# A change to a kernel

A Trainium2 kernel in Tile for eight cores. Each change is traced through the code before it is run; then its result is given, and at the end why.

## The inputs

From the reference program:

~~~python
D_MODEL = 1024
BATCH = 1
SEQ = 2048
DEPTH = 2
N_A_LAYERS = DEPTH // 2
N_B_LAYERS = DEPTH - N_A_LAYERS
GLA_HEADS = 4
GLA_KEY_DIM = D_MODEL // 2
GLA_VAL_DIM = D_MODEL
GLA_HEAD_K = GLA_KEY_DIM // GLA_HEADS
GLA_HEAD_V = GLA_VAL_DIM // GLA_HEADS
GLA_GATE_RANK = 16
GLA_GATE_NORMALIZER = 16.0
GLA_CHUNK = 64
GLA_SPLITS = [GLA_KEY_DIM, 2 * GLA_KEY_DIM, 2 * GLA_KEY_DIM + GLA_VAL_DIM, 2 * GLA_KEY_DIM + 2 * GLA_VAL_DIM]
GLA_IN_DIM = 2 * GLA_KEY_DIM + 2 * GLA_VAL_DIM + GLA_GATE_RANK
SB_HEADS = 16
SB_HEAD_DIM = D_MODEL // SB_HEADS
SB_WIDTH = SB_HEADS * SB_HEAD_DIM
SB_QBLOCK = 128
RMS_EPS = 1e-6
kernel_name = 'yoco_gla_stickbreaking_adaln'
_first_inputs = setup_float32
_narrow_inputs = setup_float32
~~~

The reference program's inputs, by name, type and shape, before any split over the cores:

~~~text
x: bfloat16 [1, 2048, 1024]
c: bfloat16 [1, 1024]
norm_gain: bfloat16 [2, 1024]
w_ada: bfloat16 [2, 1024, 3072]
b_ada: bfloat16 [2, 3072]
gla_w_in: bfloat16 [1, 1024, 3088]
gla_w_gk2: bfloat16 [1, 16, 512]
gla_b_gk: bfloat16 [1, 512]
gla_o_gain: bfloat16 [1, 256]
gla_w_out: bfloat16 [1, 1024, 1024]
kv_gain: bfloat16 [1024]
kv_w_ada: bfloat16 [1024, 2048]
kv_b_ada: bfloat16 [2048]
w_kv: bfloat16 [1024, 2048]
sb_w_in: bfloat16 [1, 1024, 2048]
sb_w_out: bfloat16 [1, 1024, 1024]
final_gain: bfloat16 [1024]
~~~

## The kernel

This version passes the check below.

~~~python
from concourse import mybir
import concourse.bass as bass
F = mybir.ActivationFunctionType
fp32 = mybir.dt.float32
bf = mybir.dt.bfloat16
ALU = mybir.AluOpType
G = [list(range(8))]
EPS = 1e-6
NEG = -30000.0
ALL = ("core_a", "core_b", "hbm")
SYNC = mybir.DependencyInfo(mybir.DependencyClass.Sync, mybir.DependencyReason.DATA)
NOSYNC = mybir.DependencyInfo(mybir.DependencyClass.NoSync, mybir.DependencyReason.DATA)
def input_shard_spec():
    return {
        "x": (None, ALL, None),
        "w_ada": (None, None, ALL),
        "b_ada": (None, ALL),
        "kv_w_ada": (None, ALL),
        "kv_b_ada": (ALL,),
    }
class Queue:
    def __init__(self, tc, eng):
        self.tc, self.eng, self.last = tc, eng, None
    def link(self, ins):
        if self.last is not None:
            self.tc.add_manual_dep(ins, self.last.name, NOSYNC, reason="engine order")
        self.last = ins
    def __getattr__(self, name):
        f = getattr(self.eng, name)
        def call(*a, **k):
            r = f(*a, **k)
            self.link(r.ins)
            return r
        return call
def kernel(tc, ins, outs):
    nc = tc.nc
    out = outs[0]
    pid = nc.sync.partition_id()
    x1_dram = nc.dram_tensor("x1_all", [2048, 1024], bf)
    V, A, PE, L = Queue(tc, nc.vector), Queue(tc, nc.scalar), Queue(tc, nc.tensor), Queue(tc, nc.gpsimd)
    mm = PE.matmul
    cm = []
    def enter(c):
        cm.append(c)
        return c.__enter__()
    P = enter(tc.sbuf_pool(name="persist", bufs=1))
    PA = enter(tc.psum_pool(name="psa", bufs=2))
    PB = enter(tc.psum_pool(name="psb", bufs=3))
    PO = enter(tc.psum_pool(name="pso", bufs=1))
    def psa(shape, dt=fp32):
        return PA.tile(shape, dt, tag="a", name="a")
    def psb(shape, dt=fp32):
        return PB.tile(shape, dt, tag="b", name="b")
    class Exchange:
        def __init__(self, shared, sems):
            self.c = tc.collective(replica_groups=G, shared_outs=shared, sems=sems)
            self.cc = self.c.__enter__()
            for i in self.cc.barrier_signals:
                L.link(i)
            self.sent = []
        def send(self, dst, src, sem=0, **k):
            self.sent.append((self.cc.sems[sem], self.cc.remote_dma_broadcast_einops(dst, src, remote_sem=self.cc.sems[sem], **k), dst))
            L.link(self.cc.last_trigger.ins)
            return self
        def close(self):
            for s, inc, dst in self.sent:
                self.cc.wait_inc(s, inc, acquire=[dst])
            self.c.__exit__(None, None, None)
            return self.cc
    def after(dma, cc):
        tc.add_manual_dep(dma.ins, cc.last_trigger.ins.name, SYNC, reason="load behind exchange")
    mhalf = P.tile([128, 1], fp32, name="mhalf")
    V.memset(mhalf[:], -0.5)
    def rstd_of(dst, acc, n):
        V.tensor_scalar(out=dst, in0=acc, scalar1=1.0 / n, scalar2=EPS, op0=ALU.mult, op1=ALU.add)
        L.tensor_tensor(out=dst, in0=dst, in1=mhalf[:].to_broadcast([128, dst.shape[-1]]), op=ALU.pow)
    wkvqg = {n: P.tile([128, 8, 128], bf, name=f"w_{n}") for n in "kvqg"}
    ws = {n: P.tile([128, 8, 128], bf, name=f"ws_{n}") for n in "kqgv"}
    wo2 = P.tile([128, 8, 1024], bf, name="wo2")
    fgain = {2: P.tile([128, 512], bf, name="fgain2"), 4: P.tile([128, 256], bf, name="fgain4")}
    gbc1 = P.tile([128, 1024], bf, name="gbc1")
    mods = P.tile([128, 64], fp32, name="mods")
    x1n = P.tile([128, 2, 1024], bf, name="x1n")
    bias = P.tile([128, 4], fp32, name="bias")
    bv = P.tile([1, 128], bf, name="bv")
    ones1 = P.tile([1, 128], bf, name="ones1")
    ident = P.tile([128, 128], bf, name="ident")
    negm = P.tile([128, 128], bf, name="negm")
    pair = {2: P.tile([128, 128], fp32, name="pair2"), 4: P.tile([128, 128], fp32, name="pair4")}
    with tc.sbuf_pool(name="s1", bufs=1) as S:
        pka = S.tile([34, 128], bf, name="pka")
        pkb = S.tile([12, 128], bf, name="pkb")
        wa = [S.tile([128, 8, 384], bf, name="wa0", tag="W1"), S.tile([128, 8, 384], bf, name="wa1", tag="W1"),
              S.tile([128, 8, 256], bf, name="wa2")]
        xt = S.tile([128, 2, 1024], bf, name="xt")
        q2 = nc.scalar
        q2.dma_start(out=pka[26:34, :], in_=ins["c"].rearrange("b (k p) -> (b k) p", p=128))
        q2.dma_start(out=pka[0:16, :], in_=ins["norm_gain"].rearrange("l (k p) -> (l k) p", p=128))
        nc.sync.dma_start(out=wa[0][:], in_=ins["w_ada"][0].rearrange("(k p) n -> p k n", p=128))
        q2.dma_start(out=pka[20:26, :], in_=ins["b_ada"].rearrange("l (k p) -> (l k) p", p=128))
        q2.dma_start(out=pka[16:20, :], in_=ins["gla_b_gk"].rearrange("l (k p) -> (l k) p", p=128))
        nc.sync.dma_start(out=xt[:], in_=ins["x"][0].rearrange("(j p) d -> p j d", p=128))
        win = ins["gla_w_in"][0].rearrange("(k p) n -> p k n", p=128)
        wgk = S.tile([128, 8, 16], bf, name="wgk")
        nc.sync.dma_start(out=wgk[:], in_=win[:, :, 3072:3088])
        wgk2 = S.tile([16, 512], bf, name="wgk2")
        nc.sync.dma_start(out=wgk2[:], in_=ins["gla_w_gk2"][0])
        wik = S.tile([128, 8, 512], bf, name="wik")
        nc.sync.dma_start(out=wik[:], in_=win[:, :, 512:1024])
        q2.dma_start(out=pkb[0:8, :], in_=ins["kv_gain"].rearrange("(k p) -> k p", p=128))
        q2.dma_start(out=pkb[8:10, :], in_=ins["gla_o_gain"].rearrange("l (k p) -> (l k) p", p=128))
        q2.dma_start(out=pkb[10:12, :], in_=ins["kv_b_ada"].rearrange("(k p) -> k p", p=128))
        sc = S.tile([128, 8], bf, name="sc")
        A.activation(out=sc[:, 0:1], in_=mhalf[:], func=F.Silu)
        wz = S.tile([128, 512], bf, name="wz")
        V.memset(wz[:], 0.0)
        V.memset(ones1[:], 1.0)
        L.memset(ident[:], 0.0)
        L.affine_select(out=ident[:], in_=ident[:], pattern=[[-1, 128]], compare_op=ALU.not_equal,
                        fill=1.0, base=0, channel_multiplier=1)
        rmask = S.tile([128, 16, 64], fp32, name="rmask", tag="F3")
        L.memset(rmask[:], 1.0)
        L.memset(rmask[:, :, 0:1], 0.0)
        rmask2 = S.tile([128, 4, 4], fp32, name="rmask2")
        L.memset(rmask2[:], 1.0)
        L.memset(rmask2[:, :, 0:1], 0.0)
        snd = S.tile([128, 8, 130], bf, name="snd")
        V.memset(snd[:], 0.0)
        pf = S.tile([128, 8, 128], fp32, name="pf")
        V.memset(pf[:, 0, :], 0.0)
        def warm(n):
            wp_ = psa([128, 1024])
            for i in range(n):
                mm(wp_[:, 0:512], wz[:, 0:128], wz[:], start=True, stop=True)
        warm(8)
        adag = S.tile([128, 8, 3], fp32, name="adag0")
        ex = Exchange([adag[:]], 1)
        acc0 = S.tile([128, 2], fp32, name="acc0")
        sqx = S.tile([128, 2, 1024], bf, name="sqx", tag="B1")
        rs0 = S.tile([128, 2], fp32, name="rs0")
        xn = S.tile([128, 2, 1024], bf, name="xn", tag="B2")
        V.scalar_tensor_tensor(out=sqx[:, 1, :], in0=xt[:, 1, :], scalar=1.0, in1=xt[:, 1, :], op0=ALU.mult, op1=ALU.mult,
                               accum_out=acc0[:, 1:2])
        A.activation(out=sqx[:, 0, :], in_=xt[:, 0, :], func=F.Square, accum_out=acc0[:, 0:1])
        pkaT = psb([128, 34], bf)
        PE.transpose(pkaT[:], pka[:], ident[0:34, 0:34])
        pkf = P.tile([128, 34], fp32, name="pkf")
        V.tensor_copy(out=pkf[:], in_=pkaT[:])
        A.activation(out=sc[:], in_=pkf[:, 26:34], func=F.Silu)
        rstd_of(rs0[:], acc0[:], 1024.0)
        def ada(adal, js, parts):
            adap = psb([128, len(js)])
            for i, j in enumerate(js):
                w, jj = (wa[0], j) if j < 3 else (wa[1], j - 3) if j < 6 else (wa[2], j - 6)
                for k in range(8):
                    mm(adap[:, i:i + 1], w[:, k, 128 * jj:128 * jj + 128], sc[:, k:k + 1], start=(k == 0), stop=(k == 7))
            i = 0
            for b in parts:
                n = b.shape[-1]
                V.tensor_tensor(out=adal[:, i:i + n], in0=adap[:, i:i + n], in1=b, op=ALU.add)
                i += n
        adal0 = S.tile([128, 3], fp32, name="adal0")
        ada(adal0, [0, 1, 2], [pkf[:, 20:23]])
        ex.send(adag[:], adal0[:], repeat="R p f -> S p R f")
        cc = ex.close()
        rcv = S.tile([128, 8, 130], bf, name="rcv")
        ex = Exchange([rcv[:]], 1)
        wiv = P.tile([128, 8, 1024], bf, name="wiv", tag="X0")
        after(nc.sync.dma_start(out=wiv[:], in_=win[:, :, 1024:2048]), cc)
        wiq = S.tile([128, 8, 512], bf, name="wiq")
        after(nc.sync.dma_start(out=wiq[:], in_=win[:, :, 0:512]), cc)
        wig = P.tile([128, 8, 1024], bf, name="wig", tag="X1")
        after(nc.sync.dma_start(out=wig[:], in_=win[:, :, 2048:3072]), cc)
        xTp = [psb([128, 4, 256], bf), psb([128, 4, 256], bf)]
        for j in range(2):
            V.tensor_scalar_mul(xn[:, j, :], xt[:, j, :], rs0[:, j:j + 1])
            for k in range(8):
                PE.transpose(xTp[k // 4][:, k % 4, 128 * j:128 * j + 128], xn[:, j, 128 * k:128 * k + 128], ident[:])
        warm(3)
        pkbT = psb([128, 12], bf)
        PE.transpose(pkbT[:], pkb[:], ident[0:12, 0:12])
        V.tensor_copy(out=mods[:, 0:24].rearrange("p (r j) -> p r j", j=3), in_=adag[:])
        a0 = S.tile([128, 8], fp32, name="a0")
        V.scalar_tensor_tensor(out=a0[:], in0=mods[:, 8:16], scalar=1.0, in1=pkf[:, 0:8], op0=ALU.add, op1=ALU.mult)
        hT = S.tile([128, 8, 256], bf, name="hT")
        for k in range(4):
            V.tensor_scalar(out=hT[:, k, :], in0=xTp[0][:, k, :], scalar1=a0[:, k:k + 1], scalar2=mods[:, k:k + 1],
                            op0=ALU.mult, op1=ALU.add)
            A.activation(out=hT[:, k + 4, :], in_=xTp[1][:, k, :], func=F.Identity, scale=a0[:, k + 4:k + 5], bias=mods[:, k + 4:k + 5])
        pkg = P.tile([128, 12], fp32, name="pkg")
        V.tensor_copy(out=pkg[:], in_=pkbT[:])
        nbgk = S.tile([128, 4], fp32, name="nbgk")
        V.tensor_scalar_mul(nbgk[:], pkf[:, 16:20], -1.0)
        gmask = S.tile([128, 2, 64], bf, name="gmask")
        L.memset(gmask[:], 1.0)
        gm2 = gmask[:].rearrange("p a b -> p (a b)")
        L.affine_select(out=gm2, in_=gm2, pattern=[[1, 128]], compare_op=ALU.is_ge, fill=0.0, base=0, channel_multiplier=-1)
        scm = S.tile([128, 8, 128], bf, name="scm")
        L.memset(scm[64:128, :, 0:64], 0.0)
        identf = S.tile([128, 128], fp32, name="identf")
        L.tensor_copy(out=identf[:], in_=ident[:])
        L.memset(negm[:], NEG)
        L.affine_select(out=negm[:], in_=negm[:], pattern=[[-1, 128]], compare_op=ALU.is_ge, fill=0.0, base=0, channel_multiplier=1)
        for n in (2, 4):
            L.memset(pair[n][:], 0.0)
            for base in range(128 // n - 128, 128, 128 // n):
                L.affine_select(out=pair[n][:], in_=pair[n][:], pattern=[[-1, 128]], compare_op=ALU.not_equal,
                                fill=1.0 / 1024, base=base, channel_multiplier=1)
        fl = lambda t: t[:].rearrange("p a b -> p (a b)")
        fl4 = lambda t: t[:].rearrange("p a b c -> p (a b c)")
        lr = psb([16, 256])
        for k in range(8):
            mm(lr[:], wgk[:, k, :], hT[:, k, :], start=(k == 0), stop=(k == 7))
        lrs = S.tile([16, 256], bf, name="lrs")
        V.tensor_copy(out=lrs[:], in_=lr[:])
        kp = psa([128, 4, 256])
        gkp = psa([128, 4, 256])
        for h in range(4):
            for k in range(8):
                mm(kp[:, h, :], wik[:, k, 128 * h:128 * h + 128], hT[:, k, :], start=(k == 0), stop=(k == 7))
            if h == 0:
                for hh in range(4):
                    mm(gkp[:, hh, :], wgk2[:, 128 * hh:128 * hh + 128], lrs[:], start=True, stop=True)
        spg = S.tile([128, 4, 256], fp32, name="spg", tag="F1")
        for h in range(4):
            A.activation(out=spg[:, h, :], in_=gkp[:, h, :], func=F.Softplus, scale=-1.0, bias=nbgk[:, h:h + 1])
        tick = S.tile([128, 1], fp32, name="tick")
        A.activation(out=tick[:], in_=spg[:, 3, 255:256], func=F.Exp, scale=-1.0)
        bs = S.tile([128, 16, 64], fp32, name="bs")
        V.tensor_tensor_scan(out=fl(bs), data0=fl(rmask), data1=fl(spg), initial=0.0, op0=ALU.mult, op1=ALU.add)
        bl = S.tile([128, 4, 4], fp32, name="bl")
        V.tensor_copy(out=fl(bl), in_=bs[:, :, 63])
        df = S.tile([128, 16, 64], fp32, name="df", tag="F2")
        V.tensor_tensor(out=df[:], in0=fl(bl).unsqueeze(2).to_broadcast([128, 16, 64]), in1=bs[:], op=ALU.subtract)
        ci = S.tile([128, 4, 4], fp32, name="ci")
        V.tensor_tensor_scan(out=fl(ci), data0=fl(rmask2), data1=fl(bl), initial=0.0, op0=ALU.mult, op1=ALU.add)
        ekt = S.tile([128, 4, 4, 64], bf, name="ekt", tag="K2")
        ek = S.tile([128, 4, 4, 64], bf, name="ek")
        eq = S.tile([128, 4, 256], bf, name="eq")
        dec = S.tile([128, 4, 4], fp32, name="dec")
        decP = S.tile([128, 4, 2], fp32, name="decP")
        ec = S.tile([128, 4, 4], fp32, name="ec")
        kT = S.tile([128, 4, 4, 64], bf, name="kT", tag="K1")
        A.copy(fl4(kT), fl(kp))
        A.activation(out=fl4(ekt), in_=fl(df), func=F.Exp, scale=-1.0 / 16)
        A.activation(out=fl(dec), in_=fl(bl), func=F.Exp, scale=-1.0 / 16)
        A.activation(out=fl(ec), in_=fl(ci), func=F.Exp, scale=-1.0 / 16)
        dec2 = dec[:].rearrange("p h (t c) -> p h t c", c=2)
        kmix = S.tile([128, 8, 2, 64], bf, name="kmix")
        kte = S.tile([128, 8, 2, 64], bf, name="kte", tag="K3")
        kT2 = kT[:].rearrange("p h (t c) i -> p (h t) c i", c=2)
        ekt2 = ekt[:].rearrange("p h (t c) i -> p (h t) c i", c=2)
        V.tensor_tensor(out=kmix[:, :, 0, :], in0=kT2[:, :, 0, :], in1=ekt2[:, :, 0, :], op=ALU.mult)
        V.tensor_tensor(out=kte[:, :, 1, :], in0=kT2[:, :, 1, :], in1=ekt2[:, :, 1, :], op=ALU.mult)
        V.tensor_tensor(out=kte[:, :, 0, :], in0=kmix[:, :, 0, :],
                        in1=dec2[:, :, :, 1].rearrange("p h t -> p (h t)").unsqueeze(2).to_broadcast([128, 8, 64]), op=ALU.mult)
        V.tensor_tensor(out=decP[:], in0=dec2[:, :, :, 0], in1=dec2[:, :, :, 1], op=ALU.mult)
        V.tensor_copy(out=snd[:, :, 128].rearrange("p (h e) -> p h e", e=2), in_=ec[:, :, 3:4].to_broadcast([128, 4, 2]))
        v = S.tile([128, 2, 1024], bf, name="v")
        ktn = S.tile([128, 8, 128], bf, name="ktn")
        sl = S.tile([128, 4, 256], bf, name="sl")
        def tok_proj(dst, w, tt, n):
            for k in range(8):
                mm(dst, hT[:, k, 128 * tt:128 * tt + 128], w[:, k, 512 * n:512 * n + 512], start=(k == 0), stop=(k == 7))
        def state(tt):
            ip = psa([128, 4, 256])
            for h in range(4):
                mm(ip[:, h, :], ktn[:, 2 * h + tt, :], v[:, tt, 256 * h:256 * h + 256], start=True, stop=True)
            return ip
        vp = psa([128, 1024])
        tok_proj(vp[:, 0:512], wiv, 0, 0)
        tok_proj(vp[:, 512:1024], wiv, 0, 1)
        A.copy(v[:, 0, :], vp[:])
        vp = [psb([128, 512]), psb([128, 512])]
        tok_proj(vp[0][:], wiv, 1, 0)
        A.copy(v[:, 1, 0:512], vp[0][:])
        ktp = psb([128, 8, 128], bf)
        for i in range(8):
            PE.transpose(ktp[:, i, :], kte[:, i, :, :].rearrange("p a b -> p (a b)"), ident[:])
        V.tensor_copy(out=ktn[:], in_=ktp[:])
        tok_proj(vp[1][:], wiv, 1, 1)
        ip = state(0)
        A.copy(fl(sl), fl(ip))
        V.tensor_copy(out=v[:, 1, 512:1024], in_=vp[1][:])
        ip = state(1)
        for h in range(4):
            V.scalar_tensor_tensor(out=snd[:, 2 * h:2 * h + 2, 0:128], in0=sl[:, h, :].rearrange("p (a b) -> p a b", a=2),
                                   scalar=decP[:, h, 1:2], in1=ip[:, h, :].rearrange("p (a b) -> p a b", a=2),
                                   op0=ALU.mult, op1=ALU.add)
        ex.send(rcv[:], snd[:], rearrange="R p S f -> S p R f")
        cc = ex.close()
        sin = S.tile([128, 8, 128], bf, name="sin")
        ex = Exchange([sin[:]], 1)
        after(nc.sync.dma_start(out=wa[1][:], in_=ins["w_ada"][1].rearrange("(k p) n -> p k n", p=128)), cc)
        after(nc.sync.dma_start(out=wa[2][:], in_=ins["kv_w_ada"].rearrange("(k p) n -> p k n", p=128)), cc)
        A.activation(out=fl4(ek), in_=fl(bs), func=F.Exp, scale=1.0 / 16)
        A.activation(out=fl(eq), in_=fl(bs), func=F.Exp, scale=-1.0 / 16)
        ek2 = ek[:].rearrange("p h (t c) i -> p (h t) c i", c=2)
        ke0 = S.tile([128, 8, 64], bf, name="ke0")
        V.tensor_tensor(out=kmix[:, :, 1, :], in0=kT2[:, :, 1, :], in1=ek2[:, :, 1, :], op=ALU.mult)
        V.tensor_tensor(out=ke0[:], in0=kT2[:, :, 0, :], in1=ek2[:, :, 0, :], op=ALU.mult)
        qp = psa([128, 4, 256])
        for h in range(4):
            for k in range(8):
                mm(qp[:, h, :], wiq[:, k, 128 * h:128 * h + 128], hT[:, k, :], start=(k == 0), stop=(k == 7))
        qT = S.tile([128, 4, 256], bf, name="qT")
        gcol0 = S.tile([128, 8, 128], fp32, name="gcol0", tag="F2")
        A.copy(gcol0[:], mods[:, 16:24].unsqueeze(2).to_broadcast([128, 8, 128]))
        A.mul(fl(qT), fl(qp), 128.0 ** -0.5)
        decf = S.tile([128, 8], fp32, name="decf")
        V.tensor_copy(out=decf[:], in_=rcv[:, :, 128])
        for r in range(7):
            V.scalar_tensor_tensor(out=pf[:, r + 1, :], in0=pf[:, r, :], scalar=decf[:, r:r + 1], in1=rcv[:, r, 0:128],
                                   op0=ALU.mult, op1=ALU.add)
        ret = S.tile([128, 8, 128], bf, name="ret", tag="K2")
        V.tensor_copy(out=ret[:], in_=pf[:])
        ex.send(sin[:], ret[:], rearrange="R p S f -> S p R f")
        cc = ex.close()
        adag1 = S.tile([128, 8, 5], fp32, name="adag1")
        ex = Exchange([adag1[:]], 1)
        wout = S.tile([128, 8, 1024], bf, name="wout")
        wo_ = ins["gla_w_out"][0].rearrange("(k p) n -> p k n", p=128)
        for n in range(2):
            after(nc.sync.dma_start(out=wout[:, :, 512 * n:512 * n + 512], in_=wo_[:, :, 512 * n:512 * n + 512]), cc)
        qe = S.tile([128, 8, 2, 64], bf, name="qe")
        V.tensor_tensor(out=fl4(qe), in0=fl(qT), in1=fl(eq), op=ALU.mult)
        qb = S.tile([128, 8, 2, 64], bf, name="qb")
        V.tensor_copy(out=qb[:, :, 0, :], in_=qe[:, :, 0, :])
        V.tensor_tensor(out=qb[:, :, 1, :], in0=qe[:, :, 1, :],
                        in1=dec2[:, :, :, 0].rearrange("p h t -> p (h t)").unsqueeze(2).to_broadcast([128, 8, 64]), op=ALU.mult)
        qs = S.tile([128, 4, 128], bf, name="qs")
        V.tensor_tensor(out=qs[:], in0=qb[:].rearrange("p (h t) c i -> p h t (c i)", t=2)[:, :, 1, :],
                        in1=decP[:, :, 0:1].to_broadcast([128, 4, 128]), op=ALU.mult)
        sg = S.tile([128, 2, 1024], bf, name="sg")
        def gproj(tt):
            gp = psa([128, 1024])
            tok_proj(gp[:, 0:512], wig, tt, 0)
            tok_proj(gp[:, 512:1024], wig, tt, 1)
            A.activation(out=sg[:, tt, :], in_=gp[:], func=F.Silu)
        def columns(dst, gcol):
            gbp = psa([128, 8, 128])
            for k in range(8):
                mm(gbp[:, k, :], gcol[:, k, :], identf[:], start=True, stop=True)
            A.copy(dst[:], fl(gbp))
        gproj(0)
        gbc0 = S.tile([128, 1024], bf, name="gbc0")
        columns(gbc0, gcol0)
        scp = psa([128, 8, 2, 64])
        for i in range(8):
            mm(scp[0:64, i, 0, :], ke0[:, i, :], qe[:, i, 0, :], start=True, stop=True)
            mm(scp[:, i, 1, :], kmix[:, i, :, :].rearrange("p a b -> p (a b)"), qe[:, i, 1, :], start=True, stop=True)
        scm4 = scm[:].rearrange("p a (c i) -> p a c i", c=2)
        V.tensor_tensor(out=scm4[0:64, :, 0, :], in0=scp[0:64, :, 0, :],
                        in1=gmask[0:64, 0, :].unsqueeze(1).to_broadcast([64, 8, 64]), op=ALU.mult)
        V.tensor_tensor(out=scm4[:, :, 1, :], in0=scp[:, :, 1, :],
                        in1=gmask[:, 1, :].unsqueeze(1).to_broadcast([128, 8, 64]), op=ALU.mult)
        adal1 = S.tile([128, 5], fp32, name="adal1")
        ada(adal1, [3, 4, 5, 6, 7], [pkf[:, 23:26], pkg[:, 10:12]])
        ex.send(adag1[:], adal1[:], repeat="R p f -> S p R f")
        cc = ex.close()
        wkv = ins["w_kv"].rearrange("(k p) n -> p k n", p=128)
        wsb = ins["sb_w_in"][0].rearrange("(k p) n -> p k n", p=128)
        after(nc.sync.dma_start(out=wkvqg["k"][:], in_=wkv[:, :, bass.ds(pid * 128, 128)]), cc)
        after(nc.sync.dma_start(out=wkvqg["q"][:], in_=wsb[:, :, bass.ds(pid * 128, 128)]), cc)
        after(nc.sync.dma_start(out=wkvqg["v"][:], in_=wkv[:, :, bass.ds(pid * 128 + 1024, 128)]), cc)
        after(nc.sync.dma_start(out=wkvqg["g"][:], in_=wsb[:, :, bass.ds(pid * 128 + 1024, 128)]), cc)
        after(nc.sync.dma_start(out=wo2[:], in_=ins["sb_w_out"][0].rearrange("(k p) n -> p k n", p=128)), cc)
        fg = ins["final_gain"]
        for n in (2, 4):
            R, cw = 128 // n, 1024 // n
            for j in range(n):
                after(nc.sync.dma_start(out=fgain[n][R * j:R * j + R, :], in_=fg[cw * j:cw * j + cw].partition_broadcast(R)), cc)
        sqo = S.tile([128, 2, 1024], bf, name="sqo", tag="B1")
        acco = S.tile([128, 8], fp32, name="acco")
        rso = S.tile([128, 8], fp32, name="rso")
        yn = S.tile([128, 2, 1024], bf, name="yn", tag="B2")
        yT = S.tile([128, 8, 256], bf, name="yT")
        acc1 = S.tile([128, 2, 2], fp32, name="acc1")
        rs1 = S.tile([128, 2], fp32, name="rs1")
        op = {}
        def o_tile(tt):
            op[tt] = psa([128, 1024])
            for h in range(4):
                hs = slice(256 * h, 256 * h + 256)
                sh = sin[:, 2 * h:2 * h + 2, :].rearrange("p a b -> p (a b)")
                mm(op[tt][:, hs], scm[:, 2 * h + tt, :], v[:, tt, hs], start=True, stop=False)
                qbt = qb[:, 2 * h + tt, :, :].rearrange("p a b -> p (a b)")
                if tt:
                    mm(op[tt][:, hs], qbt, sl[:, h, :], start=False, stop=False)
                    mm(op[tt][:, hs], qs[:, h, :], sh, start=False, stop=True)
                else:
                    mm(op[tt][:, hs], qbt, sh, start=False, stop=True)
            for h in range(4):
                hs = slice(256 * h, 256 * h + 256)
                A.activation(out=sqo[:, tt, hs], in_=op[tt][:, hs], func=F.Square, accum_out=acco[:, 4 * tt + h:4 * tt + h + 1])
            a4 = slice(4 * tt, 4 * tt + 4)
            rstd_of(rso[:, a4], acco[:, a4], 256.0)
        def o_norm(tt):
            for h in range(4):
                hs = slice(256 * h, 256 * h + 256)
                V.scalar_tensor_tensor(out=yn[:, tt, hs], in0=op[tt][:, hs], scalar=rso[:, 4 * tt + h:4 * tt + h + 1],
                                       in1=sg[:, tt, hs], op0=ALU.mult, op1=ALU.mult)
        def y_tile(tt):
            ts = slice(128 * tt, 128 * tt + 128)
            for e in range(2):
                yp = psb([128, 4, 128], bf)
                for h in range(4):
                    PE.transpose(yp[:, h, :], yn[:, tt, 256 * h + 128 * e:256 * h + 128 * e + 128], ident[:])
                dst = yT[:].rearrange("p (h e) t -> p h e t", e=2)[:, :, e, ts]
                if e:
                    V.tensor_scalar_mul(dst, yp[:], pkg[:, 9:10])
                else:
                    A.mul(dst, yp[:], pkg[:, 8:9])
        xg = [P.tile([128, 8, 8, 128], bf, name=f"xg{p}", tag=f"X{p}") for p in range(2)]
        xnn = S.tile([128, 2, 1024], bf, name="xnn", tag="B2")
        mix = S.tile([128, 2, 1024], bf, name="mix", tag="F1")
        xn2 = [P.tile([128, 8, 128], bf, name=f"xn2_{p}") for p in range(2)]
        wps = {}
        def w_out(tt, n):
            wps[tt, n] = psb([128, 512])
            for k in range(8):
                mm(wps[tt, n][:], yT[:, k, 128 * tt:128 * tt + 128], wout[:, k, 512 * n:512 * n + 512], start=(k == 0), stop=(k == 7))
        def x1_half(tt, n):
            ns = slice(512 * n, 512 * n + 512)
            V.tensor_tensor(out=mix[:, tt, ns], in0=wps[tt, n][:], in1=gbc0[:, ns], op=ALU.mult)
            V.tensor_tensor(out=x1n[:, tt, ns], in0=mix[:, tt, ns], in1=xt[:, tt, ns], op=ALU.add)
            A.activation(out=sqo[:, tt, ns], in_=x1n[:, tt, ns], func=F.Square, accum_out=acc1[:, tt, n:n + 1])
        def x1_norm(tt):
            V.tensor_tensor(out=rs1[:, tt:tt + 1], in0=acc1[:, tt, 0:1], in1=acc1[:, tt, 1:2], op=ALU.add)
            rstd_of(rs1[:, tt:tt + 1], rs1[:, tt:tt + 1], 1024.0)
            V.tensor_scalar_mul(xnn[:, tt, :], x1n[:, tt, :], rs1[:, tt:tt + 1])
            for e in range(2):
                tp = psb([128, 4, 128], bf)
                for k in range(4):
                    PE.transpose(tp[:, k, :], xnn[:, tt, 512 * e + 128 * k:512 * e + 128 * k + 128], ident[:])
                if e:
                    A.copy(xn2[tt][:, 4:8, :], tp[:])
                else:
                    V.tensor_copy(out=xn2[tt][:, 0:4, :], in_=tp[:])
        akv = S.tile([128, 8], fp32, name="akv")
        aq = S.tile([128, 8], fp32, name="aq")
        shb = S.tile([128, 2, 8], bf, name="shb")
        ex = Exchange([t[:] for t in xg] + [x1_dram[:, :]], 3)
        o_tile(0)
        gproj(1)
        o_norm(0)
        o_tile(1)
        y_tile(0)
        w_out(0, 0)
        o_norm(1)
        x1_half(0, 0)
        w_out(0, 1)
        y_tile(1)
        x1_half(0, 1)
        w_out(1, 0)
        x1_norm(0)
        ex.send(xg[0][:], xn2[0][:], sem=0, repeat="R p k t -> S p R k t")
        x1_half(1, 0)
        w_out(1, 1)
        V.tensor_copy(out=mods[:, 24:48].rearrange("p (r j) -> p r j", j=3), in_=adag1[:, :, 0:3])
        V.tensor_copy(out=mods[:, 48:64].rearrange("p (r j) -> p r j", j=2), in_=adag1[:, :, 3:5])
        V.scalar_tensor_tensor(out=akv[:], in0=mods[:, 56:64], scalar=1.0, in1=pkg[:, 0:8], op0=ALU.add, op1=ALU.mult)
        V.scalar_tensor_tensor(out=aq[:], in0=mods[:, 32:40], scalar=1.0, in1=pkf[:, 8:16], op0=ALU.add, op1=ALU.mult)
        V.tensor_copy(out=shb[:, 0, :], in_=mods[:, 48:56])
        V.tensor_copy(out=shb[:, 1, :], in_=mods[:, 24:32])
        gcol1 = S.tile([128, 8, 128], fp32, name="gcol1", tag="F2")
        A.copy(gcol1[:], mods[:, 40:48].unsqueeze(2).to_broadcast([128, 8, 128]))
        x1_half(1, 1)
        columns(gbc1, gcol1)
        x1_norm(1)
        ex.send(xg[1][:], xn2[1][:], sem=1, repeat="R p k t -> S p R k t")
        ex.send(x1_dram[:, :], x1n[:], sem=2, repeat="R p j d -> S (R j p) d")
        cc = ex.close()
        for k in range(8):
            V.tensor_scalar_mul(ws["k"][:, k, :], wkvqg["k"][:, k, :], akv[:, k:k + 1])
            A.mul(ws["q"][:, k, :], wkvqg["q"][:, k, :], aq[:, k:k + 1])
        L.tensor_tensor(out=ws["g"][:], in0=wkvqg["g"][:], in1=aq[:].unsqueeze(2).to_broadcast([128, 8, 128]), op=ALU.mult)
        for k in range(8):
            V.tensor_scalar_mul(ws["v"][:, k, :], wkvqg["v"][:, k, :], akv[:, k:k + 1])
        bp = psb([128, 4])
        for i, n in enumerate("kqg"):
            for k in range(8):
                mm(bp[:, i:i + 1], wkvqg[n][:, k, :], shb[:, 0 if n == "k" else 1, k:k + 1], start=(k == 0), stop=(k == 7))
        V.tensor_copy(out=bias[:, 0:3], in_=bp[:, 0:3])
        V.tensor_scalar_mul(bias[:, 1:2], bias[:, 1:2], 0.125)
        bvp = psb([1, 128])
        for k in range(8):
            mm(bvp[:], shb[:, 0, k:k + 1], wkvqg["v"][:, k, :], start=(k == 0), stop=(k == 7))
        V.tensor_copy(out=bv[:], in_=bvp[:])
    for k in range(8):
        (V if k < 5 else L).tensor_tensor(out=wo2[:, k, :], in0=wo2[:, k, :], in1=gbc1[:], op=ALU.mult)
    LEAD = 3
    LAG = 3
    with tc.sbuf_pool(name="s2", bufs=1) as S2, tc.sbuf_pool(name="ap", bufs=LEAD + 3) as AP_, tc.sbuf_pool(name="wp", bufs=4) as WP, \
            tc.sbuf_pool(name="fin", bufs=2) as FN:
        zero = S2.tile([128, 1024], fp32, name="zero")
        V.memset(zero[:], 0.0)
        qT1 = S2.tile([128, 8, 2, 128], bf, name="qT1")
        kT1 = S2.tile([128, 8, 2, 128], bf, name="kT1")
        gT1 = S2.tile([128, 8, 2, 128], bf, name="gT1")
        v1 = S2.tile([128, 8, 2, 128], bf, name="v1")
        qf = qT1[:].rearrange("p a b c -> p (a b c)")
        kf = kT1[:].rearrange("p a b c -> p (a b c)")
        gf = gT1[:].rearrange("p a b c -> p (a b c)")
        now = [0]
        late = []
        def defer(f):
            late.append((now[0], f))
        def flush(age):
            while late and late[0][0] <= now[0] - age:
                late.pop(0)[1]()
        pend = []
        def unit(p, rq, names):
            rs = slice(4 * rq, 4 * rq + 4)
            for n in names:
                pr = psb([128, 4, 128])
                if n == "v":
                    for r in range(4):
                        for k in range(8):
                            mm(pr[:, r, :], xg[p][:, 4 * rq + r, k, :], ws["v"][:, k, :], start=(k == 0), stop=False)
                        mm(pr[:, r, :], ones1[:], bv[:], start=False, stop=True)
                        yield
                else:
                    for k in range(8):
                        mm(pr[:], ws[n][:, k, :], xg[p][:, rs, k, :], start=(k == 0), stop=(k == 7))
                        if k % 2:
                            yield
                pend.append((n, p, rs, pr))
        def whole(p, rq, names):
            for n in names:
                list(unit(p, rq, n))
                evac()
        def evac():
            while pend:
                n, p, rs, pr = pend.pop(0)
                if n == "v":
                    A.copy(v1[:, rs, p, :], pr[:])
                elif n == "k":
                    A.activation(out=kT1[:, rs, p, :], in_=pr[:], func=F.Identity, bias=bias[:, 0:1])
                elif n == "q":
                    A.activation(out=qT1[:, rs, p, :], in_=pr[:], func=F.Identity, scale=0.125, bias=bias[:, 1:2])
                else:
                    sgm = FN.tile([128, 4, 128], bf, tag="sgm", name="sgm")
                    gpre = FN.tile([128, 4, 128], bf, tag="gpre", name="gpre")
                    A.activation(out=sgm[:], in_=pr[:], func=F.Sigmoid, bias=bias[:, 2:3])
                    A.activation(out=gpre[:], in_=pr[:], func=F.Identity, bias=bias[:, 2:3])
                    defer(lambda o=gT1[:, rs, p, :], a=gpre, b=sgm: V.tensor_tensor(out=o, in0=a[:], in1=b[:], op=ALU.mult))
        def cuts(T):
            W = 128 * (T + 1)
            e = [W, 0] if T < 8 else [W, 512, 0] if T < 12 else [W, 1024, 0] if T < 15 else [W, 1024, 512, 0]
            return [(T, b, a) for a, b in zip(e, e[1:])]
        steps = [cuts(0) + cuts(1) + cuts(2)] + [[c] for T in range(3, 16) for c in cuts(T)]
        NS = len(steps)
        where = {}
        for s, st in enumerate(steps):
            o = 0
            for j, c in enumerate(st):
                where[c] = (s, o + j, o)
                o += c[2] - c[1]
        groups = [range(0, 4), range(4, 8), range(8, 12), range(12, 14), range(14, 16)]
        of = {T: g for g, ts in enumerate(groups) for T in ts}
        last = [max(s for s, st in enumerate(steps) if st[-1][0] in ts) for ts in groups]
        a_t, w_t, wT_t, og_t, ov_t, orc_t, rows_t, x1r_t, yg_t, edge = {}, {}, {}, {}, {}, {}, {}, {}, {}, {}
        def segs(c):
            T, s0, s1 = c
            return [(c, a, min(a + 512, s1)) for a in range(s0, s1, 512)][::-1]
        def z_seg(c, b0, b1):
            T, s0, s1 = c
            s, ao, _ = where[c]
            W, w = 128 * (T + 1), b1 - b0
            z = psa([128, 2, 512])
            for h in range(2):
                mm(z[:, h, 0:w], qf[64 * h:64 * h + 64, 128 * T:128 * T + 128], kf[64 * h:64 * h + 64, b0:b1],
                   start=True, stop=(b1 < W))
            if b1 == W:
                for h in range(2):
                    mm(z[:, h, w - 128:w], negm[:], ident[:], start=False, stop=True)
            A.activation(out=a_t[s][:, :, ao + b0 - s0:ao + b1 - s0], in_=z[:, :, 0:w], func=F.Sigmoid, scale=-1.0)
        def x_seg(c, b0, b1):
            s, _, wo = where[c]
            nb, c0 = (b1 - b0) // 128, (b0 - c[1] + wo) // 128
            tp = psb([128, nb, 2, 128], bf)
            for b in range(nb):
                for h in range(2):
                    PE.transpose(tp[:, b, h, :], w_t[s][:, h, 128 * (c0 + b):128 * (c0 + b) + 128], ident[:])
            A.copy(wT_t[s][:, c0:c0 + nb, :, :], tp[:])
        def scan(c):
            T, s0, s1 = c
            s, ao, wo = where[c]
            n, a, wt = s1 - s0, a_t[s], w_t[s]
            top = s1 == 128 * (T + 1)
            if not top:
                L.tensor_copy(out=a[:, :, ao + n:ao + n + 1], in_=edge[T])
            for h in range(2):
                ah = a[:, h, ao:ao + n]
                V.tensor_tensor_scan(out=ah[:, ::-1], data0=ah[:, ::-1], data1=zero[:, 0:n],
                                     initial=1.0 if top else edge[T][:, h, :], op0=ALU.mult, op1=ALU.add)
                L.tensor_tensor(out=wt[:, h, wo:wo + n], in0=a[:, h, ao + 1:ao + n + 1], in1=ah, op=ALU.subtract)
            edge[T] = a[:, :, ao:ao + 1]
        def pv(c):
            T, s0, s1 = c
            s, _, wo = where[c]
            if s1 == 128 * (T + 1):
                ov_t[T] = PO.tile([128, 128], fp32, tag="o", name="o")
            ov = ov_t[T]
            for b in range(s1 // 128 - 1, s0 // 128 - 1, -1):
                for h in range(2):
                    mm(ov[64 * h:64 * h + 64, :], v1[:, b // 2, b % 2, 64 * h:64 * h + 64], wT_t[s][:, b + (wo - s0) // 128, h, :],
                       start=(b == T), stop=(b == 0), skip_group_check=True)
            if s0 == 0:
                ovs = FN.tile([128, 128], bf, tag="ovs", name="ovs", bufs=4)
                A.copy(ovs[:], ov[:])
                defer(lambda: gate(T, ovs))
        def rows_of(g):
            R = 16 * len(groups[g])
            return R, 128 // R, 8 * R
        def gate(T, ovs):
            g = of[T]
            if T == groups[g][0]:
                og_t[g] = FN.tile([128, 8, rows_of(g)[0]], bf, tag="og", name="og")
            o = 128 * (T - groups[g][0])
            V.tensor_tensor(out=og_t[g][:].rearrange("p a b -> p (a b)")[:, o:o + 128], in0=ovs[:],
                            in1=gf[:, 128 * T:128 * T + 128], op=ALU.mult)
        ex_t = {}
        def open_a2a(g):
            R = rows_of(g)[0]
            x1r_t[g] = FN.tile([R, 1024], bf, tag="x1r", name="x1r")
            nc.sync.dma_start(out=x1r_t[g][:], in_=x1_dram[bass.ds(pid * R + 128 * groups[g][0], R), :])
            orc_t[g] = FN.tile([128, 8, R], bf, tag="orc", name="orc")
            ex_t["e"] = Exchange([orc_t[g][:]], 1)
        def send_a2a(g):
            ex_t["e"].send(orc_t[g][:], og_t[g][:], rearrange="R p S f -> S p R f")
            ex_t["e"].close()
        def rows1(g):
            R, n, cw = rows_of(g)
            fo = psb([128, cw])
            for k in range(9):
                for j in range(n):
                    fh, hs = fo[R * j:R * j + R, :], slice(cw * j, cw * j + cw)
                    tp = dict(tile_position=(0, R * j)) if R == 32 else {}
                    if k:
                        mm(fh, orc_t[g][:, k - 1, :], wo2[:, k - 1, hs], start=False, stop=(k == 8), skip_group_check=True, **tp)
                    else:
                        mm(fh, ident[0:R, 0:R], x1r_t[g][:, hs], start=True, stop=False, skip_group_check=True, **tp)
            x2 = FN.tile([128, cw], fp32, tag="x2", name="x2")
            sqf = FN.tile([128, cw], bf, tag="sqf", name="sqf")
            acc = FN.tile([128, 1], fp32, tag="acc", name="acc")
            A.activation(out=sqf[:], in_=fo[:], func=F.Square, accum_out=acc[:])
            A.copy(x2[:], fo[:])
            tot = psb([128, 1])
            mm(tot[:], pair[n][:], acc[:], start=True, stop=True)
            rows_t[g] = (x2, tot)
        def rows2(g):
            rf = FN.tile([128, 1], fp32, tag="rf", name="rf")
            V.tensor_scalar_add(rf[:], rows_t[g][1][:], EPS)
            L.tensor_tensor(out=rf[:], in0=rf[:], in1=mhalf[:], op=ALU.pow)
            rows_t[g] = (rows_t[g][0], rf)
        def open_y(*gs):
            for i, g in enumerate(gs):
                yg_t[g] = P.tile([128, 8, rows_of(g)[2]], bf, tag=f"X{i}", name="yg")
            ex_t["e"] = Exchange([yg_t[g][:] for g in gs], len(gs))
        def rows3(g):
            R, n, cw = rows_of(g)
            y = FN.tile([128, cw], bf, tag="y", name="y")
            x2, rf = rows_t[g]
            V.scalar_tensor_tensor(out=y[:], in0=x2[:], scalar=rf[:], in1=fgain[n][:], op0=ALU.mult, op1=ALU.mult)
            rows_t[g] = y
        def send_y(g, sem=0):
            ex_t["e"].send(yg_t[g][:], rows_t[g][:], sem=sem, repeat="R p f -> S p R f")
        def store(*gs):
            ex_t["e"].close()
            for g in gs:
                R, n, cw = rows_of(g)
                for j in range(n):
                    t0 = 128 * groups[g][0]
                    nc.sync.dma_start(out=out[0, t0:t0 + 8 * R, cw * j:cw * j + cw].rearrange("(r p) d -> p r d", p=R),
                                      in_=yg_t[g][R * j:R * j + R, :, :])
        def start(s):
            a_t[s] = AP_.tile([128, 2, 1027], fp32, tag="a", name="a")
            for c in steps[s]:
                if c[2] == 128 * (c[0] + 1):
                    e = where[c][1] + c[2] - c[1]
                    V.memset(a_t[s][:, :, e:e + 1], 1.0)
            return [g for c in steps[s] for g in segs(c)]
        units = {0: [(0, 1, "k")], 1: [(0, 1, "q"), (1, 0, "g")], 2: [(1, 1, "k")], 3: [(1, 1, "q")], 4: [(0, 1, "v")],
                 5: [(1, 1, "v")], 6: [(0, 1, "g")], 7: [(1, 1, "g")]}
        todo = {}
        def at(s, f, *a):
            todo.setdefault(s, []).append(lambda: f(*a))
        for g in range(3):
            s = last[g] + LAG + 1
            at(s + 2, open_a2a, g)
            at(s + 3, send_a2a, g)
            r = s + (6, 6, 4)[g]
            at(r, rows1, g)
            at(r + 2 - g // 2, rows2, g)
            at(r + 2 - g // 2, open_y, g)
            at(r + 3 - g // 2, rows3, g)
            at(r + 4 - g // 2, send_y, g)
            at(r + 4 - g // 2, store, g)
        at(NS + LAG, open_a2a, 3)
        at(NS + LAG, send_a2a, 3)
        whole(0, 0, "kqvg")
        whole(1, 0, "kq")
        for s in range(LEAD):
            for z in start(s):
                z_seg(*z)
            if s == 0:
                whole(1, 0, "v")
        for s in range(NS + LAG + 1):
            now[0] = s
            zs = start(s + LEAD) if s + LEAD < NS else []
            xs = []
            if 0 <= s - LAG < NS:
                wT_t[s - LAG] = WP.tile([128, 8, 2, 128], bf, tag="wT", name="wT", bufs=3)
                xs = [g for c in steps[s - LAG] for g in segs(c)]
            us = [x for u in units.get(s, ()) for x in [unit(*u)]]
            un = (None for u in us for _ in u)
            for j in range(max(len(zs), len(xs), 1)):
                if j < len(zs):
                    z_seg(*zs[j])
                evac()
                next(un, None)
                if j < len(xs):
                    x_seg(*xs[j])
                next(un, None)
            if s < NS:
                w_t[s] = WP.tile([128, 2, 1024], bf, tag="w", name="w")
                for c in steps[s]:
                    scan(c)
            flush(2 if s < NS else 1)
            if 0 <= s - LAG - 1:
                for c in steps[s - LAG - 1]:
                    pv(c)
            for f in todo.pop(s, ()):
                f()
            list(un)
        flush(0)
        for s in sorted(todo):
            for f in todo[s]:
                f()
        open_a2a(4)
        send_a2a(4)
        rows1(3)
        rows2(3)
        rows3(3)
        open_y(3, 4)
        send_y(3)
        rows1(4)
        rows2(4)
        rows3(4)
        send_y(4, 1)
        store(3, 4)
    for c in reversed(cm):
        c.__exit__(None, None, None)
~~~

## The check

Each version is built for the chip and then run in the instruction-level simulator with its race detector on. The run must end, and the outputs must be finite and agree with the reference within bounds. A version can fail by a data race, a semaphore race, a deadlock, NaN or inf, wrong values, a read of memory that it has not written, or a refusal by the build. The simulator fills memory that was never written with NaN and refuses most reads of bytes that still belong to an earlier tile. Tile gives a tile its slot at its first write; tiles of one tag take their slots in the order in which the code first writes them, while other ready work may be reordered; a deadlock over slots is found when the kernel is built. The race detector takes semaphore waits and drains, with what follows from them, as order. Queue order serves between TensorE's matmuls and transposes, except in the row-tile case below; on another engine it does not order a compute instruction's write after an earlier compute instruction's read, whatever the distance. It also counts as data races, when nothing orders them, two engines on one PSUM bank and 32-partition quadrant, reads included; two matmuls from different row tiles of one tiling mode into one bank and quadrant; and two Pool instructions in which different Q7 cores both read or both write the same 16 partitions, the cores being counted from each operand's start partition. A wait on an engine's compute instruction covers its earlier compute instructions. Most reads of SBUF or PSUM bytes last written under another tensor's name are refused, padding included.

## Change 1, to the kernel above

~~~diff
--- before.py
+++ after.py
@@ -490,7 +490,7 @@
     for k in range(8):
         (V if k < 5 else L).tensor_tensor(out=wo2[:, k, :], in0=wo2[:, k, :], in1=gbc1[:], op=ALU.mult)
     LEAD = 3
-    LAG = 3
+    LAG = 2
     with tc.sbuf_pool(name="s2", bufs=1) as S2, tc.sbuf_pool(name="ap", bufs=LEAD + 3) as AP_, tc.sbuf_pool(name="wp", bufs=4) as WP, \
             tc.sbuf_pool(name="fin", bufs=2) as FN:
         zero = S2.tile([128, 1024], fp32, name="zero")
@@ -510,14 +510,14 @@
             while late and late[0][0] <= now[0] - age:
                 late.pop(0)[1]()
         pend = []
-        def unit(p, rq, names):
-            rs = slice(4 * rq, 4 * rq + 4)
+        def unit(p, r0, r1, names):
+            rs, nr = slice(r0, r1), r1 - r0
             for n in names:
-                pr = psb([128, 4, 128])
+                pr = psb([128, nr, 128])
                 if n == "v":
-                    for r in range(4):
+                    for r in range(nr):
                         for k in range(8):
-                            mm(pr[:, r, :], xg[p][:, 4 * rq + r, k, :], ws["v"][:, k, :], start=(k == 0), stop=False)
+                            mm(pr[:, r, :], xg[p][:, r0 + r, k, :], ws["v"][:, k, :], start=(k == 0), stop=False)
                         mm(pr[:, r, :], ones1[:], bv[:], start=False, stop=True)
                         yield
                 else:
@@ -526,9 +526,9 @@
                         if k % 2:
                             yield
                 pend.append((n, p, rs, pr))
-        def whole(p, rq, names):
+        def whole(p, r0, r1, names):
             for n in names:
-                list(unit(p, rq, n))
+                list(unit(p, r0, r1, n))
                 evac()
         def evac():
             while pend:
@@ -540,8 +540,8 @@
                 elif n == "q":
                     A.activation(out=qT1[:, rs, p, :], in_=pr[:], func=F.Identity, scale=0.125, bias=bias[:, 1:2])
                 else:
-                    sgm = FN.tile([128, 4, 128], bf, tag="sgm", name="sgm")
-                    gpre = FN.tile([128, 4, 128], bf, tag="gpre", name="gpre")
+                    sgm = FN.tile([128, rs.stop - rs.start, 128], bf, tag="sgm", name="sgm")
+                    gpre = FN.tile([128, rs.stop - rs.start, 128], bf, tag="gpre", name="gpre")
                     A.activation(out=sgm[:], in_=pr[:], func=F.Sigmoid, bias=bias[:, 2:3])
                     A.activation(out=gpre[:], in_=pr[:], func=F.Identity, bias=bias[:, 2:3])
                     defer(lambda o=gT1[:, rs, p, :], a=gpre, b=sgm: V.tensor_tensor(out=o, in0=a[:], in1=b[:], op=ALU.mult))
@@ -595,7 +595,8 @@
                 ah = a[:, h, ao:ao + n]
                 V.tensor_tensor_scan(out=ah[:, ::-1], data0=ah[:, ::-1], data1=zero[:, 0:n],
                                      initial=1.0 if top else edge[T][:, h, :], op0=ALU.mult, op1=ALU.add)
-                L.tensor_tensor(out=wt[:, h, wo:wo + n], in0=a[:, h, ao + 1:ao + n + 1], in1=ah, op=ALU.subtract)
+                e = V if h and s >= NS - 3 else L
+                e.tensor_tensor(out=wt[:, h, wo:wo + n], in0=a[:, h, ao + 1:ao + n + 1], in1=ah, op=ALU.subtract)
             edge[T] = a[:, :, ao:ao + 1]
         def pv(c):
             T, s0, s1 = c
@@ -657,7 +658,8 @@
             rows_t[g] = (rows_t[g][0], rf)
         def open_y(*gs):
             for i, g in enumerate(gs):
-                yg_t[g] = P.tile([128, 8, rows_of(g)[2]], bf, tag=f"X{i}", name="yg")
+                pool, tag = (P, f"X{i}") if len(gs) > 1 else (S2, "yg")
+                yg_t[g] = pool.tile([128, 8, rows_of(g)[2]], bf, tag=tag, name="yg")
             ex_t["e"] = Exchange([yg_t[g][:] for g in gs], len(gs))
         def rows3(g):
             R, n, cw = rows_of(g)
@@ -682,31 +684,33 @@
                     e = where[c][1] + c[2] - c[1]
                     V.memset(a_t[s][:, :, e:e + 1], 1.0)
             return [g for c in steps[s] for g in segs(c)]
-        units = {0: [(0, 1, "k")], 1: [(0, 1, "q"), (1, 0, "g")], 2: [(1, 1, "k")], 3: [(1, 1, "q")], 4: [(0, 1, "v")],
-                 5: [(1, 1, "v")], 6: [(0, 1, "g")], 7: [(1, 1, "g")]}
+        units = {0: [(0, 4, 6, "kq")], 1: [(0, 0, 4, "g")], 2: [(1, 0, 4, "g"), (1, 4, 6, "k")], 3: [(1, 4, 6, "q")],
+                 4: [(0, 4, 6, "v")], 5: [(1, 4, 6, "v")], 6: [(0, 4, 6, "g")], 7: [(1, 4, 6, "g")], 8: [(0, 6, 8, "k")],
+                 9: [(0, 6, 8, "q")], 10: [(1, 6, 8, "k")], 11: [(1, 6, 8, "q")], 12: [(0, 6, 8, "v")], 13: [(1, 6, 8, "v")],
+                 14: [(0, 6, 8, "g")], 15: [(1, 6, 8, "g")]}
         todo = {}
         def at(s, f, *a):
             todo.setdefault(s, []).append(lambda: f(*a))
         for g in range(3):
             s = last[g] + LAG + 1
             at(s + 2, open_a2a, g)
-            at(s + 3, send_a2a, g)
-            r = s + (6, 6, 4)[g]
+            at(s + 2, send_a2a, g)
+            r = (10, 13, 20)[g]
             at(r, rows1, g)
-            at(r + 2 - g // 2, rows2, g)
-            at(r + 2 - g // 2, open_y, g)
-            at(r + 3 - g // 2, rows3, g)
-            at(r + 4 - g // 2, send_y, g)
-            at(r + 4 - g // 2, store, g)
-        at(NS + LAG, open_a2a, 3)
-        at(NS + LAG, send_a2a, 3)
-        whole(0, 0, "kqvg")
-        whole(1, 0, "kq")
+            at(r + 1, rows2, g)
+            at(r + 1, open_y, g)
+            at(r + 2, rows3, g)
+            at(r + 3 - g // 2, send_y, g)
+            at(r + 3 - g // 2, store, g)
+        at(NS, open_a2a, 3)
+        at(NS, send_a2a, 3)
+        whole(0, 0, 4, "kqv")
+        whole(1, 0, 4, "kq")
         for s in range(LEAD):
             for z in start(s):
                 z_seg(*z)
             if s == 0:
-                whole(1, 0, "v")
+                whole(1, 0, 4, "v")
         for s in range(NS + LAG + 1):
             now[0] = s
             zs = start(s + LEAD) if s + LEAD < NS else []
~~~

### Trace

1. The diff, in order.
   - `LAG` goes from 3 to 2, which sets when `x_seg`, `pv` and the `open_a2a`/`send_a2a` todo entries of groups 0 to 2 run.
   - `unit`/`whole` take `r0, r1`; `pr` becomes `[128, nr, 128]` in PSUM tag "b" (3 banks).
   - `sgm`/`gpre` get `rs.stop - rs.start` rows in the FN tags (2 slots).
   - `scan` puts the h=1 subtraction on V for s >= NS-3.
   - `open_y` puts a lone group's `yg` into S2 tag "yg" (1 slot); the pair keeps X0 and X1.
   - `units` is respread over steps 0 to 15, and todo times, the group 3 exchange and the prologue calls change.

2. Step numbers. `steps[0]` holds T0-T2. T3-T7 take steps 1-5, T8-T11 take 6-13 in pairs, T12-T14 take 14-19, and T15 takes 20-22. NS = 23, `last` = 1, 5, 13, 17, 22, and the loop runs to s = 25.

3. LAG 2 at the ends. At s=2 `x_seg` handles step 0, whose `w_t[0]` was written by `scan` at s=0. At s=3 `pv` handles step 0. At s=24 `x_seg` takes step 22, and at s=25 `pv` takes step 22 while the x part is skipped by `s - LAG < NS`. `w` has 4 slots and lives from s to s+2; `wT` has 3 and lives from s+2 to s+3. Both fit.

4. Are k and q written before each `z_seg`? Block T is r = T//2, p = T%2, and `z_seg` for step n is emitted at s = n-3.
   - The prologue writes k and q for r 0-3, both p, so T0-T7 are covered.
   - T8 (step 6, s=3) needs p0 r4: `0: [(0, 4, 6, "kq")]` is evacuated at s=1.
   - T9 (step 8, s=5) needs p1 r4: k from unit 2 is evacuated at s=3, q from unit 3 at s=4.
   - T12 (step 14, s=11): units 8 and 9 are evacuated at 9 and 10.
   - T13 (step 16, s=13): units 10 and 11 are evacuated at 11 and 12.
   
   Columns stop at 128*(T+1), so T8 reads blocks up to 8 only. No unwritten block is read.

5. v before `pv`, at step+3. T8's `pv` starts at s=9, with v p0 r4-5 evacuated at 5. T9's starts at 11, with p1 evacuated at 6. T12's starts at 17, with units 12 and 13 evacuated at 13 and 14. Block 9 is not touched by T8.

6. g before `gate`, the closest margin. The p0 r0-3 unit at s=1 is evacuated at s=2 and its multiply is queued with age stamp 2. The p1 r0-3 unit at s=2 is evacuated at s=3, stamp 3, before that step's `pv`, which queues gates T0-T2, also stamp 3. `late.pop(0)` is first in, first out, so at s=5 the p1 multiply precedes gate T1. For r4-5, multiplies are emitted at 9 and 10, and gate T8 is queued at 10. For r6-7 they come at 17 and 18, and gate T12 is queued at 18. `gT1` is always written first.

7. FN slots. `sgm`/`gpre` are made at s = 2, 3, 7, 8, 15, 16; the first two are consumed at 4 and 5, so two slots suffice. A tag is sized to its largest tile, and smaller later tiles are read only as written. `ovs` peaks at four (T0-T2 at s=3, T3 at s=4), and the flush at s=5 precedes T4's `pv`; it has bufs=4.

8. Could three PSUM "b" banks deadlock? At s=0 the k and q results both wait until s=1, with no transposes. At s=2 the g result, the k result and one `tp` make three, and `A.copy` frees `tp` before the next. At s=10 the pending k result, `fo` and `tot` make three. At s=11 `evac` frees k before q's `pr` takes a bank; `tot`, `pr` and `tp` make three. s=13 and s=14 repeat this with v and g. At s=20 there is no unit. Every allocation is freed by something emitted earlier.

9. Accumulation in the shortened `pr`. Each r group starts with `start=(k == 0)` and ends before the next start in that bank; the Trainium skill's PSUM page says a start clears bits and leaves data, so finished groups survive. For k/q, N = 256 fits one bank.

10. Exchange schedule, with the single `ex_t["e"]`. A2A 0: opened, sent and closed at 6. A2A 1: at 10, after `rows1(0)`. y 0: opened 11, sent and closed 13. y 1: 14 to 16. A2A 2: 18. y 2: 21 to 22. A2A 3: 23. No two are open together. Gates precede sends: T3's `pv` is at 4, its flush at 6 before todo; T7's are 8 and 10; T11's 16 and 18; T13's 20 and 22, sent at 23. `rows3` is registered before `send_y`, so group 2's share of s=22 is in order.

11. Receive buffers. `orc`/`x1r` have two slots; group 2 opens at 18 after `rows1(0)` at 10, and 3 and 4 fill two. `og(4)` first appears in the flush at 23, reusing the group 2 slot sent at 18.

12. Why `yg` moved: xg is read until step 15, while `yg(0)` opens at 11; in X0 it would have waited for reads emitted later. S2 avoids that. The single S2 slot is reused at 14 after `store(0)` at 13, and at 21 after `store(1)` at 16. X0 and X1 are next taken by `open_y(3, 4)`, after every xg read. Peers fill all eight ranks of each `yg`, so no padding is read.

13. Space in the second phase, small tiles rounded to 32 bytes. Persist: 79,904. S2: 4,096 + 4×4,096 + 8,192 = 28,672. AP: 6×8,224 = 49,344. WP: 16,384 + 12,288 = 28,672. FN: 2×10,304 + 1,024 = 21,632. Total 208,224. The SBUF page gives about 208 KiB, leaving about 4,600. The first phase, unchanged, sums to about 212,190, so the larger peak already fits.

14. V in `scan`, steps 20-22. Inputs are SBUF fp32 tiles from partition 0, so there is no quadrant split, and `tensor_tensor` is legal there. V writes `wt[:, 1]`, L writes `wt[:, 0]`: disjoint bytes. V reads the column L copied by `L.tensor_copy(out=a[:, :, ao + n:ao + n + 1]`, a cross-engine dependency on tile bytes which Tile orders with a semaphore; that copy is emitted first. The scan result on V's own queue is likewise a tracked dependency.

15. Weighing. The riskiest new accesses are the g multiply against gate T1 at s=5, closed by the FIFO `late.pop(0)[1]()`, and `yg(0)` opening while xg is live, closed by `(S2, "yg")`. Bank and slot counts reach their limit without exceeding it. No fault was found; the forecast is a pass.

Verdict before the run: it passes the check (chance of passing: 88 in 100).

### Result

The version passed the check.

## Why change 1 passed

A near version read memory that it had not written, or went out of bounds:

~~~text
concourse.bass_interp.WorkerFailure: Worker process crashed during simulation: 1 (exit code 1), 2 (exit code 1), 3 (exit code 1), 4 (exit code 1), 5 (exit code 1), 6 (exit code 1), 7 (exit code 1), 8 (exit code 1)
Worker 1 raised RuntimeError: Attempt to read data for sbuf tensor qT1_941 (id: 112) accessed memory that's potentially conflicting with
- wa1_137 (line 93, id: 31)
(The other workers' errors are in this exception's `raised`, and on stderr.)
~~~

From that version to this one:

~~~diff
--- before.py
+++ after.py
@@ -685,8 +685,8 @@
                     V.memset(a_t[s][:, :, e:e + 1], 1.0)
             return [g for c in steps[s] for g in segs(c)]
-        units = {0: [(0, 4, 6, "kq")], 1: [(0, 0, 4, "g")], 2: [(1, 0, 4, "g")], 3: [(1, 4, 6, "k")], 4: [(1, 4, 6, "q")],
-                 5: [(0, 4, 6, "v")], 6: [(1, 4, 6, "v")], 7: [(0, 4, 6, "g")], 8: [(1, 4, 6, "g")], 9: [(0, 6, 8, "k")],
-                 10: [(0, 6, 8, "q")], 11: [(1, 6, 8, "k")], 12: [(1, 6, 8, "q")], 13: [(0, 6, 8, "v")], 14: [(1, 6, 8, "v")],
-                 15: [(0, 6, 8, "g")], 16: [(1, 6, 8, "g")]}
+        units = {0: [(0, 4, 6, "kq")], 1: [(0, 0, 4, "g")], 2: [(1, 0, 4, "g"), (1, 4, 6, "k")], 3: [(1, 4, 6, "q")],
+                 4: [(0, 4, 6, "v")], 5: [(1, 4, 6, "v")], 6: [(0, 4, 6, "g")], 7: [(1, 4, 6, "g")], 8: [(0, 6, 8, "k")],
+                 9: [(0, 6, 8, "q")], 10: [(1, 6, 8, "k")], 11: [(1, 6, 8, "q")], 12: [(0, 6, 8, "v")], 13: [(1, 6, 8, "v")],
+                 14: [(0, 6, 8, "g")], 15: [(1, 6, 8, "g")]}
         todo = {}
         def at(s, f, *a):
~~~

One of the tightest places is q for block 9; blocks 12 and 13 have the same margin. In the step loop `z_seg(*zs[j])` stands before `evac()`, so a unit finished by `list(un)` at the end of step s is written only after the first `z_seg` of step s+1. Block T9 is step 8, so its first `z_seg` is emitted at s=5. The change gives `2: [(1, 0, 4, "g"), (1, 4, 6, "k")], 3: [(1, 4, 6, "q")]`: q is evacuated at s=4, a full step early.

The near version had `4: [(1, 4, 6, "q")]`. At s=4 there are two trips of j, so at most four `next` calls; the unit ends on the fifth, in `list(un)`. Its `evac()` came at s=5 after T9's first `z_seg`, which therefore read `qT1` bytes not yet written and last held by `wa1`. That is what the message reports. The block is not named, but `Queue.link` keeps TensorE's instructions in code order, and T9's first `z_seg` is the first late read of `qT1` in it. `10: [(0, 6, 8, "q")]` and `12: [(1, 6, 8, "q")]` were late in the same way for T12 at s=11 and T13 at s=13.

Tile orders accesses as the code emits them, so no wait could repair this. The refusal rule comes from the check; the order comes from the code.

The trace in hindsight. Step 4 decided it: T8 at s=3, T9 at s=5, T12 at s=11 and T13 at s=13 each find q evacuated by 1, 4, 10 and 12, which recounts correctly. It did not state that `z_seg` precedes `evac()` within a trip, the detail that makes a one-step slip fatal, but its margins are whole steps, so the conclusion stands.

The sums in step 13 for the second phase recount to 208,224, leaving about 4,600. The pass shows, for the simulator, that the slots, banks and space of steps 7, 8 and 13 fit and that the V/L split of step 14 is ordered. The chip was not run.

To carry over. When projection work is respread over pipeline steps, compare the step and the position within it where each result is evacuated with the first read of that block; here a result evacuated in the reader's own step comes after the first `z_seg`.
